# A change to a kernel

A Trainium2 kernel in Tile. Each change is traced through the code before it is run; then its result is given, and at the end why.

## The inputs

From the reference program:

~~~python
D_MODEL = 1024
BATCH = 1
SEQ = 512
DEPTH = 1
HEAD_DIM = 64
MEM_LEN = 256
GRID_W = 64
NA_HEADS = D_MODEL // (2 * HEAD_DIM)
NA_WIN_ROWS = 8
NA_WIN_COLS = 16
DIL_PAIRS = ((128, 1), (512, 4), (2048, 16))
DIL_GROUPS = len(DIL_PAIRS)
DIL_HEADS_PER_GROUP = D_MODEL // (4 * HEAD_DIM)
DIL_HEADS = DIL_GROUPS * DIL_HEADS_PER_GROUP
DIL_BLOCK = 128
MEM_HEADS = 4
T5_BUCKETS = 32
T5_MAX_DIST = 1024
N_GROUPS = 4
EXPERTS_PER_GROUP = 8
N_EXPERTS = N_GROUPS * EXPERTS_PER_GROUP
TOP_K = 2
D_EXPERT = D_MODEL // 2
MOE_BLOCK = 256
EPS = 1e-6
NEG_INF = -1e30
NA_W = NA_HEADS * HEAD_DIM
DIL_W = DIL_HEADS * HEAD_DIM
DIL_OUT_W = DIL_HEADS_PER_GROUP * HEAD_DIM
MEM_W = MEM_HEADS * HEAD_DIM
IN_COLS = 3 * NA_W + 3 * DIL_W + MEM_W
MIX_W = NA_W + DIL_OUT_W + MEM_W
IN_SPLITS = (NA_W, 2 * NA_W, 3 * NA_W, 3 * NA_W + DIL_W, 3 * NA_W + 2 * DIL_W, 3 * NA_W + 3 * DIL_W)
kernel_name = 'hybrid_natten_dilated_memory_hmoe_encoder'
_drawn_inputs = setup_inputs
def setup_inputs(seed: int = 0) -> dict:
    key = jax.random.key(seed)
    ks = jax.random.split(key, 18)
    f32 = jnp.float32
    def nrm(k, shape, sc):
        return jax.random.normal(k, shape, f32) * sc
    L = DEPTH
    return {
        'x': nrm(ks[0], (BATCH, SEQ, D_MODEL), 1.0),
        'mem': nrm(ks[1], (BATCH, MEM_LEN, D_MODEL), 1.0),
        'g_mix': 1.0 + nrm(ks[2], (L, D_MODEL), 0.02),
        'w_in': nrm(ks[3], (L, D_MODEL, IN_COLS), D_MODEL ** -0.5),
        'qk_gain': 1.0 + nrm(ks[4], (L, 3, 2, HEAD_DIM), 0.02),
        'na_rpb': nrm(ks[5], (L, NA_HEADS, 2 * NA_WIN_ROWS - 1, 2 * NA_WIN_COLS - 1), 0.1),
        't5_table': nrm(ks[6], (T5_BUCKETS, DIL_HEADS), 0.1),
        'g_mem': 1.0 + nrm(ks[7], (L, D_MODEL), 0.02),
        'w_mem_kv': nrm(ks[8], (L, D_MODEL, 2 * MEM_W), D_MODEL ** -0.5),
        'w_out': nrm(ks[9], (L, MIX_W, D_MODEL), MIX_W ** -0.5),
        'g_ffn': 1.0 + nrm(ks[10], (L, D_MODEL), 0.02),
        'w_r1': nrm(ks[11], (L, D_MODEL, N_GROUPS), D_MODEL ** -0.5),
        'b_r1': nrm(ks[12], (L, N_GROUPS), 0.01),
        'w_r2': nrm(ks[13], (L, D_MODEL, N_EXPERTS), D_MODEL ** -0.5),
        'b_r2': nrm(ks[14], (L, N_EXPERTS), 0.01),
        'w1': nrm(ks[15], (L, N_EXPERTS, D_MODEL, D_EXPERT), D_MODEL ** -0.5),
        'w3': nrm(ks[16], (L, N_EXPERTS, D_MODEL, D_EXPERT), D_MODEL ** -0.5),
        'w2': nrm(ks[17], (L, N_EXPERTS, D_EXPERT, D_MODEL), D_EXPERT ** -0.5),
    }
def setup_inputs(seed=0):
    import zlib
    import numpy as np
    out = dict(_drawn_inputs(seed))
    spreads = {}
    factors = {'g_mix': 3.76,
     'qk_gain': 4.464,
     'na_rpb': 2.933,
     't5_table': 3.163,
     'g_mem': 8.0,
     'b_r1': 23.648,
     'b_r2': 31.448,
     'g_ffn': 8.0}
    for name, (base, spread) in spreads.items():
        noise = np.random.default_rng([zlib.crc32(name.encode()), seed]).standard_normal(out[name].shape)
        drawn = base * np.exp(spread * noise) if base else spread * noise
        out[name] = jnp.asarray(drawn.astype(out[name].dtype))
    for name, factor in factors.items():
        out[name] = (out[name] * factor).astype(out[name].dtype)
    return out
~~~

## The kernel

This version passes the check below. Parts that the changes do not touch are left out, as marked.

~~~python
import math
from contextlib import ExitStack
import numpy as np
import concourse.bass as bass
import concourse.tile as tile
from concourse import mybir
from concourse.act_sets import SETS
from concourse.masks import make_identity
from concourse._compat import with_exitstack
F32 = mybir.dt.float32
F32R = mybir.dt.float32r
BF16 = mybir.dt.bfloat16
# ... lines 13 to 22 left out
KT = D // P
# ... lines 24 to 37 left out
def tile_encoder(ctx: ExitStack, tc, x, mem, g_mix, g_mem, g_ffk, w_in, w_kv, w_out, gains,
                 na_tab, dil_tab, w_r, b_r, w1, w3, w2, out):
    nc = tc.nc
    V = nc.vector
# ... lines 42 to 80 left out
    pts, lgs = [0], set()
# ... lines 82 to 124 left out
    def rstd_ops(st):
        return [
            ("V", 0.07, lambda: V.tensor_scalar(st[:, 1], st[:, 0], 1.0 / D, EPS, op0=ALU.mult, op1=ALU.add)),
            ("A", 0.1, lambda: nc.scalar.activation(st[:, 2], st[:, 1], AF.Ln)),
            ("A", 0.1, lambda: nc.scalar.activation(st[:, 2], st[:, 2], AF.Exp, scale=-0.5)),
            ("V", 0.07, lambda: V.tensor_mul(st[:, 3], st[:, 2], st[:, 2])),
            ("V", 0.07, lambda: V.tensor_mul(st[:, 3], st[:, 3], st[:, 1])),
            ("V", 0.07, lambda: V.tensor_scalar(st[:, 3], st[:, 3], -0.5, 1.5, op0=ALU.mult, op1=ALU.add)),
            ("V", 0.07, lambda: V.tensor_mul(st[:, 3], st[:, 3], st[:, 2])),
        ]
    def rstd_end(st):
        for _, _, op in rstd_ops(st):
# ... lines 137 to 140 left out
    for tag in [f"mix{a}{c}" for a in range(3) for c in "hl"] + [f"w{i}" for i in range(4, 2 * NW)] + ["mix3h", "mix3l"]:
# ... lines 142 to 155 left out
    class Group:
# ... lines 157 to 163 left out
        def load(self, parts=1):
            self.raw = granule("g", "wc").rearrange("p a (b c) -> p (a b) c", c=2 * P)
            src = self.src[:, self.col:self.col + 2 * P].rearrange("(k p) c -> p k c", p=P)
            for i in range(0, KT, KT // parts):
                ks = slice(i, i + KT // parts)
                nc.sync.dma_start(self.raw[:, ks], src[:, ks])
# ... lines 170 to 219 left out
    def qk_post(g, a, p, gi, order, rot, fac, dst):
# ... lines 221 to 228 left out
        V.tensor_reduce(w[:, 0], sq.rearrange("p (h d) -> p h d", d=64), axis=AX.X, op=ALU.add)
        while not rows_ready:
            yield
        V.tensor_scalar(w[:, 0], w[:, 0], rr(a), EPS, op0=ALU.mult, op1=ALU.add)
# ... lines 233 to 240 left out
        V.tensor_scalar(w[:, 2], w[:, 2], -0.5, 1.5, op0=ALU.mult, op1=ALU.add)
# ... lines 242 to 275 left out
        yield
        yield
        yield 1
        yield from pt_wait()
        q = pt("vtp")
        for i in range(4):
            nc.tensor.transpose(q[:, i * P:(i + 1) * P], vt[:, i * P:(i + 1) * P], ident)
        yield
        V.tensor_tensor(dst, q.rearrange("p (i c) -> p i c", c=P),
                        fac.unsqueeze(2).to_broadcast([P, 4, P]), op=ALU.mult)
        g.left -= 2
    def logits(qT, kT, q0, ks):
        lg = [bank(f"lg{j}", 1, f"lg{j}") for j in range(2)]
        for k0, n, c0 in ks:
            for j in range(2):
                nc.tensor.matmul(lg[j][:, c0:c0 + n], qT[j * 64:(j + 1) * 64, q0:q0 + P],
                                 kT[j * 64:(j + 1) * 64, k0:k0 + n], start=True, stop=True)
        return lg
    def softmax(lg, bias, lo, hi, pr, st, fill=True):
        if lo and fill:
            nc.gpsimd.memset(pr[:, :, 0:lo], 0.0)
        for j in range(2):
            if bias is not None:
                V.tensor_tensor_reduce(pr[:, j, lo:hi], lg[j][:, lo:hi], bias(j)[:, 0:hi - lo], 1.0, NEG,
                                       ALU.add, ALU.max, st[:, j, 0:1])
            else:
                V.tensor_reduce(st[:, j, 0:1], lg[j][:, lo:hi], axis=AX.X, op=ALU.max)
        V.tensor_scalar_mul(st[:, :, 1], st[:, :, 0], -1.0)
        for j in range(2):
            src = pr[:, j, lo:hi] if bias is not None else lg[j][:, lo:hi]
            nc.scalar.activation(pr[:, j, lo:hi], src, AF.Exp, bias=st[:, j, 1:2], accum_out=st[:, j, 2:3])
    def chunks(hi):
        return [(c, min(P, hi - c)) for c in range(0, hi, P)]
    def transpose_p(pr, cs):
        q = pt("pT")
        for j in range(2):
            for n, (c, w) in enumerate(cs):
                o = (j * len(cs) + n) * P
                nc.tensor.transpose(q[:w, o:o + P], pr[:, j, c:c + w], ident)
        return q
    def evict_p(q, cs):
        m = len(cs)
        sv = r2.tile([P, 4, P], F32, name="pTs", tag="pT", bufs=2)[:, 0:2 * m].rearrange("p (j c) q -> p j c q", c=m)
        qv = q[:, 0:2 * m * P].rearrange("p (j c q) -> p j c q", j=2, c=m)
        if all(w == P for c, w in cs):
            V.tensor_copy(sv, qv)
        else:
            for n, (c, w) in enumerate(cs):
                V.tensor_copy(sv[:w, :, n], qv[:w, :, n])
        return sv
    def pv(acc, sv, v, cs):
        for n, (c, w) in enumerate(cs):
            for j in range(2):
                nc.tensor.matmul(acc[j * 64:(j + 1) * 64, :], v(n, j)[:w, :], sv[:w, j, n, :],
                                 start=(n == 0), stop=(n == len(cs) - 1), skip_group_check=True)
    turn = [0]
    accs = {}
    live = [0]
    def acc_of(g):
        if g not in accs:
            accs[g] = bank("pv", 1, "acc")
        return accs[g]
    def ptile(name):
        live[0] += 1
        return r2.tile([P, 2, 256], F32, name=name, tag="pr", bufs=NPR)
    NPR = 4
    mixh, mixl, mixb = [None] * 8, [None] * 8, {}
    done_last = []
    def mix_tiles(k):
        t = granule("m", "mixm", F32R)
        for i in range(2):
            mixh[k // 2 * 2 + i], mixl[k // 2 * 2 + i] = t[:, 2 * i], t[:, 2 * i + 1]
    def mix_store(k, src, a=None):
        if k < 4:
            if a not in mixb:
                mixb[a] = [r1.tile([P, 4, P], F32R, name="mixb", tag=f"mix{a}{c}") for c in "hl"]
            h, l = [t[:, k] for t in mixb[a]]
        else:
            if mixh[k] is None:
                mix_tiles(k)
            h, l = (mixh[k], mixl[k]) if len(src.shape) == 2 else (by_col(mixh[k]), by_col(mixl[k]))
        nc.scalar.activation(h, src, AF.Copy)
        V.tensor_sub(l, src, h)
    def unit(g, place, a, qT, kT, ks, bias, lo, hi, v, vready, after, last, then=None):
        yield from lg_wait(0, 1)
        lg = logits(qT, kT, a * P, ks)
        yield -2
        pr = ptile("pr")
        st = r2.tile([P, 2, 4], F32, name="st", tag="st", bufs=6)
        softmax(lg, bias, lo, hi, pr, st)
        if then:
            then()
        yield
        yield 0
        V.reciprocal(st[:, :, 3], st[:, :, 2])
        for j in range(2):
            V.tensor_scalar_mul(pr[:, j, lo:hi], pr[:, j, lo:hi], st[:, j, 3:4])
        yield
        while not (vready() and turn[0] == g and pts[0] < NPT):
            yield
            yield
        q = transpose_p(pr, chunks(hi))
        live[0] -= 1
        yield 0
        sv = evict_p(q, chunks(hi))
        yield 3
        acc = acc_of(g)
        place = slice(place * P, (place + 1) * P)
        pv(acc[:, place], sv, v, chunks(hi))
        yield
        after(acc, place)
        if last:
            turn[0] += 1
    dt = granule("b", "dt")
    qTd, kTd = {}, {}
    dil = {}
    def dil_unit(hp, g, i, left):
        yield from lg_wait(0, 1)
        if g == 0:
            lo, hi = (64, 256) if i == 0 else (0, 192) if i == 3 else (0, 256)
            ks = [(384, 128, 0), (0, 64, 128)] if i == 3 else [(128 * i + lo, hi - lo, lo)]
            lg = logits(qTd[0][:, hp], kTd[0][:, hp], i * P, ks)
            yield -2
            if hp == 0:
                if i == 0:
                    dil["p"] = granule("m", "dp0")
                pr = dil["p"][:, i].rearrange("p (j c) -> p j c", j=2)
            else:
                if i % 2 == 0:
                    dil["p", i // 2] = r3.tile([P, 2, 2, 256], F32, name="dp0", tag=("qTm", "kvm")[i // 2])
                pr = dil["p", i // 2][:, i % 2]
            dil[hp, 0, i] = (pr, lo, hi)
            softmax(lg, lambda j: dt[:, 2 * hp + j, lo:hi], lo, hi, pr, dil[hp, "st"][:, i, 0], False)
        else:
            lg = [bank(f"lg{j}", 1, f"lg{j}") for j in range(2)]
            for w in range(2):
                for j in range(2):
                    hs = slice(j * 64, (j + 1) * 64)
                    nc.tensor.matmul(lg[j][:, w * P:(w + 1) * P], qTd[w + 1][hs, hp, i * P:(i + 1) * P],
                                     kTd[w + 1][hs, hp, i * P:(i + 1) * P], start=True, stop=True)
            yield -2
            pr = r1.tile([P, 2, 2, P], F32, name="dp1", tag=f"mix{2 * hp + i // 2}{'hl'[i % 2]}")
            dil[hp, 1, i] = pr
            st = dil[hp, "st"][:, i, 1:3]
            for w in range(2):
                for j in range(2):
                    V.tensor_tensor_reduce(pr[:, w, j], lg[j][:, w * P:(w + 1) * P], dt[:, 2 * hp + j, 256 + w * P:384 + w * P],
                                           1.0, NEG, ALU.add, ALU.max, st[:, w, j, 0:1])
            V.tensor_scalar_mul(st[:, :, :, 1], st[:, :, :, 0], -1.0)
            for w in range(2):
                for j in range(2):
                    nc.scalar.activation(pr[:, w, j], pr[:, w, j], AF.Exp, bias=st[:, w, j, 1:2], accum_out=st[:, w, j, 2:3])
        left[0] -= 1
    def dil_merge(hp, box):
        stt = dil[hp, "st"]
        yield
        cl = r2.tile([P, 4, 2, 2, 2], F32, name="cl", tag="nat", bufs=2)
        nat = r2.tile([P, 4, 2, 2, 2], F32, name="nat", tag="nat", bufs=2)
        for w in range(2):
            V.tensor_copy(cl[:, :, :, :, w], stt[:, :, 1:3, :, 2 * w])
        yield
        yield from pt_wait()
        q = pt("sT1")
        for j in range(4):
            nc.tensor.transpose(q[0:8, j * P:(j + 1) * P], cl[:, j].rearrange("p g h w -> p (g h w)"), ident)
        yield
        row = box_v["row"][0:8, :, 0:P]
        V.tensor_copy(row.rearrange("p i (s j) -> p i s j", j=4), q[0:8, :].rearrange("p (j i s) -> p i s j", j=4, i=4))
        yield
        yield from pt_wait()
        q = pt("sT2")
        for i in range(4):
            nc.tensor.transpose(q[:, i * 8:(i + 1) * 8], row[:, i], ident[0:8, 0:8])
        yield
        V.tensor_copy(nat.rearrange("p i g h w -> p (i g h w)"), q[:, 0:32])
        mg = [stt[:, :, 0, :, 0], nat[:, :, 0, :, 0], nat[:, :, 1, :, 0]]
        dg = [stt[:, :, 0, :, 2], nat[:, :, 0, :, 1], nat[:, :, 1, :, 1]]
        w = r2.tile([P, 6, 4, 2], F32, name="mrg", tag="mrg", bufs=2)
        V.tensor_max(w[:, 0], mg[0], mg[1])
        V.tensor_max(w[:, 0], w[:, 0], mg[2])
        for g in range(3):
            V.tensor_sub(w[:, 1 + g], mg[g], w[:, 0])
        nc.scalar.activation(w[:, 1:4], w[:, 1:4], AF.Exp)
        yield
        yield
        V.tensor_mul(w[:, 0], w[:, 1], dg[0])
        for g in (1, 2):
            V.tensor_mul(w[:, 4], w[:, 1 + g], dg[g])
            V.tensor_add(w[:, 0], w[:, 0], w[:, 4])
        V.reciprocal(w[:, 0], w[:, 0])
        for g in range(3):
            V.tensor_mul(w[:, 1 + g], w[:, 1 + g], w[:, 0])
# ... lines 468 to 474 stand in the diff
            nc.tensor.transpose(q[0:4, i * P:(i + 1) * P], al[:, i], ident)
        yield
        row2 = box_v["row"][0:4, :, 0:P]
        V.tensor_copy(row2, q[0:4, :].rearrange("p (s j) -> p j s", j=4))
        yield
        yield from pt_wait()
        q = pt("sT4")
        for j in range(4):
            nc.tensor.transpose(q[:, j * 4:(j + 1) * 4], row2[:, j], ident[0:4, 0:4])
        yield
        acl = r2.tile([P, 4, 2, 2], F32, name="acl", tag="acl", bufs=2)
        V.tensor_copy(acl.rearrange("p j g h -> p (j g h)"), q[:, 0:16])
        box.append((w, acl))
    def dil_pv(hp, g, i, box, turn_of, vready):
        yield 0
        w, acl = box[0]
        h0 = 2 * hp
        if g == 0:
            pr, lo, hi = dil[hp, 0, i]
            for j in range(2):
                V.tensor_scalar_mul(pr[:, j, lo:hi], pr[:, j, lo:hi], w[:, 1, i, j:j + 1])
        else:
            pr = dil[hp, 1, i]
            V.tensor_mul(pr, pr, acl[:, i].unsqueeze(3).to_broadcast([P, 2, 2, P]))
        yield
        while not (vready() and turn[0] == turn_of and pts[0] < NPT):
            yield
            yield
        if g == 0:
            cs = [(64, 64), (P, P)] if i == 0 else chunks(hi)
            q = transpose_p(pr, cs)
        else:
            q = pt("pT")
            for n in range(4):
                nc.tensor.transpose(q[:, n * P:(n + 1) * P], pr[:, n // 2, n % 2], ident)
        yield 0
        sv = evict_p(q, cs if g == 0 else chunks(256))
        yield 3
        acc = acc_of(turn_of)
        if g == 0:
            def v(c, j):
                h = h0 + j
                return box_v["e"][:, hp, j * 64:(j + 1) * 64] if i + c == 4 else box_v["d"][:, i + c, h * 64:(h + 1) * 64]
            pv(acc[:, i * P:(i + 1) * P], sv, v, cs)
        else:
            for w in range(2):
                for j in range(2):
                    o = 256 * (w + 1) + (h0 + j) * 64
                    nc.tensor.matmul(acc[j * 64:(j + 1) * 64, i * P:(i + 1) * P], box_v["d"][:, i, o:o + 64], sv[:, w, j],
                                     start=(w == 0), stop=(w == 1), skip_group_check=True)
        yield
        if i == 3 and g == 1:
            tmp = r3.tile([P, 512], F32, name="dtmp", tag="dtmp", bufs=1)
            nc.scalar.activation(by_tok(tmp).rearrange("p s j -> p j s"), acc.rearrange("p (j s) -> p j s", j=4), AF.Copy)
            dil[hp, "tmp"] = tmp
            turn[0] += 1
        if i == 3 and g == 0:
            tmp = dil[hp, "tmp"]
            V.tensor_add(tmp, tmp, acc)
            turn[0] += 1
            yield
            yield
            mix_store(4 + hp, by_row(tmp))
    def qk_tile(name, dt=F32):
        return big.tile([P, 2, S], dt, name=name, tag="qk", bufs=6)
    hTg = {c: [granule("h", f"hT{c}{j}", F32R) for j in range(2)] for c in "hl"}
    hT = {c: [g[:, k, :] for g in hTg[c] for k in range(4)] for c in "hl"}
    mT2 = {c: [r1.tile([P, 2, M], F32R, name=f"mT{c}{q}", tag=f"mix{q}{c}") for q in range(4)] for c in "hl"}
    mT = {c: [mT2[c][k // 2][:, k % 2, :] for k in range(KT)] for c in "hl"}
    fac = cst.tile([P, 5, 2, 4], F32, name="fac")
    box_v = {}
    def facs(kind):
        return [lambda a, i=i: fac[:, kind, i, a:a + 1] for i in range(2)]
    def qk(base, gi, order, rot, dd, key):
        def post(g, a, p):
            if key not in dd:
                dd[key] = qk_tile("qk")
                if base == QA:
                    na_prefetch(0)
                    na_prefetch(1)
# ... lines 555 to 581 left out
                box_v["a"] = big.tile([P, 4, 512], F32, name="va", tag="va")
            return v_turn(g, b, p, "col", fac[:, 3, 0], box_v["a"][:, :, (2 * n + b) * P:(2 * n + b + 1) * P])
        return Group(w_in, VA + 256 * n, post, dims=True)
    qTd, kTd, qTa, kTa = {}, {}, {}, {}
    gq = [qk(QD, 2, "cls" if w else "nat", False, qTd, w) for w in range(3)]
    gk = [qk(KD, 3, "cls" if w else "nat", w == 0, kTd, w) for w in range(3)]
    km, vm = Group(w_kv, 0, mem_k, steps=2, rows=mT), Group(w_kv, M, mem_v, steps=2, rows=mT)
    qm = Group(w_in, QM, mem_q)
    gv = [dil_v(w) for w in range(3)]
    aq = [qk(QA, 0, "col", False, qTa, n) for n in range(2)]
    ak = [qk(KA, 1, "col", True, kTa, n) for n in range(2)]
    av = [na_v(n) for n in range(2)]
    groups = [gq[0], gk[0], km, vm, qm, gq[1], gk[1], gq[2], gk[2], gv[0], gv[1], gv[2],
              aq[0], ak[0], av[0], aq[1], ak[1], av[1]]
    def room():
        return live[0] < NPR
    left = {0: [8], 1: [8]}
    boxes = {0: [], 1: []}
    TM, T12, T0, TA = (0, 1), (2, 4), (3, 5), (6, 7, 8, 8)
    def dil_logits(hp, g):
        for i in range(4):
            soft_q.append((lambda: gk[2 * g].done and (g == 1 or hp == 0 or turn[0] > TM[1]), dil_unit(hp, g, i, left[hp])))
    def mem_unit(hp, a):
        yield from unit(TM[hp], a, a, mm["q"][:, hp], mm["kv"][:, 0, hp], [(0, M, 0)], None, 0, M,
                        lambda c, j: mm["kv"][:, 1, c, (2 * hp + j) * 64:(2 * hp + j + 1) * 64], lambda: vm.done,
                        lambda acc, place: mix_store(6 + hp, acc) if a == 3 else None, a == 3)
    for hp in range(2):
        dil[hp, "st"] = r2.tile([P, 4, 3, 2, 4], F32, name="dst", tag="dst", bufs=2)
    dil_logits(0, 0)
    for hp in range(2):
        for a in range(4):
            soft_q.append((lambda: qm.done and km.done and room(), mem_unit(hp, a)))
    dil_logits(1, 0)
    for hp in range(2):
        dil_logits(hp, 1)
        out_q.append((lambda hp=hp: left[hp][0] == 0, dil_merge(hp, boxes[hp])))
        for g in (1, 0):
            for i in range(4):
                out_q.append((lambda hp=hp: bool(boxes[hp]),
                              dil_pv(hp, g, i, boxes[hp], (T12 if g else T0)[hp], lambda: all(g.done for g in gv))))
    nab = {}
    na_order = [(hp, a) for hp in range(2) for a in range(4)] + [(hp, a) for a in range(4) for hp in (2, 3)]
    def na_prefetch(n):
        if n < len(na_order) and n not in nab:
            hp, a = na_order[n]
            lo, hi = NA_KEYS[a]
            if not nab:
                box_v["b"] = rk.tile([P, 2, 2, 256], F32, name="nab", tag="G")
            nab[n] = box_v["b"][:, n % 2]
            nc.scalar.dma_start(nab[n][:, :, 0:hi - lo],
                                na_tab[2 * hp:2 * hp + 2, :, NA_COL[a]:NA_COL[a] + hi - lo].rearrange("h p c -> p h c"))
    def na_unit(n, hp, a):
        lo, hi = NA_KEYS[a]
        ks = [(384, 128, 0), (0, 64, 128)] if a == 3 else [(128 * a + lo, hi - lo, lo)]
        def after(acc, place):
            mix_store(hp, acc[:, place], a)
            if hp == 3:
                done_last.append(a)
        yield from unit(TA[hp], a if hp < 2 else a % 2 * 2 + hp - 2, a, qTa[hp // 2][:, hp % 2], kTa[hp // 2][:, hp % 2], ks,
                        lambda j: nab[n][:, j], lo, hi,
                        lambda c, j: box_v["a"][:, (a + c) % 4, (2 * hp + j) * 64:(2 * hp + j + 1) * 64], lambda: av[hp // 2].done,
                        after, a == 3 and hp != 2, lambda: na_prefetch(n + 2))
    for n, (hp, a) in enumerate(na_order):
        soft_q.append((lambda hp=hp: ak[hp // 2].done and room(), na_unit(n, hp, a)))
    st = r2.tile([P, 4, 4], F32, name="rst", tag="rst", bufs=2)
    def rows_turn(a):
        q = [bank(f"lg{j}", 1, "rT") if a % 2 else pt("rT") for j in range(2)]
        for k in range(KT):
            nc.tensor.transpose(q[k // 4][:, k % 4 * P:(k % 4 + 1) * P], x_sb[:, a, k * P:(k + 1) * P], ident)
        return q
    def rows_split(a, q, *others):
        others = list(others) + [lambda: None] * 4
        ts = []
        for j in range(2):
            t = r2.tile([P, 2, 256], F32, name="rt", tag="pr", bufs=NPR).rearrange("p a (b c) -> p (a b) c", c=P)
            V.tensor_tensor(t, q[j].rearrange("p (b c) -> p b c", c=P), gx[:, 4 * j:4 * j + 4].unsqueeze(2).to_broadcast([P, 4, P]),
                            op=ALU.mult)
            ts.append(t)
        hl = [[hTg[p][j][:, :, a * P:(a + 1) * P] for p in "hl"] for j in range(2)]
        for j in range(2):
# ... lines 662 to 668 stand in the diff
        if a >= 2:
            V.tensor_tensor_reduce(junk, x_sb[:, a], x_sb[:, a], 1.0, 0.0, ALU.mult, ALU.add, st[:, 0, a:a + 1])
        else:
            nc.scalar.activation(junk, x_sb[:, a], AF.Square, accum_out=st[:, 0, a:a + 1])
    rdr = drp.tile([S], F32, name="rdr")
    def fac_now():
        V.tensor_copy(fac[:, 0, 0], rstd_end(st))
        factor(0)
        rows_ready.append(True)
    def rows_late():
        yield
        q = rows_turn(2)
        yield
        rows_squares(2)
        rows_squares(3)
        rows_split(2, q)
        yield
        yield from lg_wait(0, 1)
        q = rows_turn(3)
        yield -1
        rows_split(3, q)
        fac_now()
        yield
        yield
        nc.scalar.dma_start(rdr.rearrange("(a p) -> p a", p=P), fac[:, 0, 0])
        for _ in range(4):
            yield
        nc.sync.dma_start(fac[:, 1, 0], rdr.rearrange("(s j) -> s j", j=4))
        nc.sync.dma_start(fac[:, 2, 0, 1:4], rdr[64:448].rearrange("(b p) -> p b", p=P))
        nc.sync.dma_start(fac[0:64, 2, 0, 0:1], rdr[448:512].rearrange("(p o) -> p o", o=1))
        for n, i, c, w in ((0, 0, 56, 8), (64, 0, 0, 8), (0, 1, 8, 16), (0, 2, 24, 16), (0, 3, 40, 16)):
            nc.sync.dma_start(fac[n:n + 8 * w, 3, 0, i:i + 1],
                                bass.AP(tensor=rdr.tensor, offset=rdr.offset + c, ap=[[1, w], [64, 8], [1, 1]]))
    def factor(n):
        V.scalar_tensor_tensor(fac[:, n, 1], fac[:, n, 0], 1.0 / 64, fac[:, n, 0], op0=ALU.mult, op1=ALU.mult)
    mem_sb = granule("m", "mem_sb")
    ms = [[mem_sb[:, 2 * a + f] for f in range(2)] for a in range(2)]
    def mem_rows():
        for _ in range(3):
            yield
            yield
        yield
        sm = r2.tile([P, 4, 4], F32, name="rst", tag="rst", bufs=2)
        for a in range(2):
            for f in range(2):
                junk = r2.tile([P, 512], BF16, name="junk", tag="pT", bufs=2)
                nc.scalar.activation(junk, ms[a][f], AF.Square, accum_out=sm[:, 0, 2 * f + a:2 * f + a + 1])
        for k in range(0, KT, 2):
            yield
            yield from pt_wait()
            q = pt("mTp")
            for j in range(2):
                for a in range(2):
                    nc.tensor.transpose(q[:, (2 * j + a) * P:(2 * j + a + 1) * P],
                                        ms[a][(k + j) // 4][:, (k + j) % 4 * P:((k + j) % 4 + 1) * P], ident)
            yield
            for j in range(2):
                s = q[:, j * M:(j + 1) * M]
                nc.scalar.activation(mT["h"][k + j], s, AF.Copy, scale=gm[:, k + j:k + j + 1])
                V.scalar_tensor_tensor(mT["l"][k + j], s, gm[:, k + j:k + j + 1], mT["h"][k + j], op0=ALU.mult, op1=ALU.subtract)
            if k == 2:
                V.tensor_add(sm[:, 0, 0:2], sm[:, 0, 0:2], sm[:, 0, 2:4])
                V.tensor_copy(fac[:, 4, 0, 0:2], rstd_end(sm[:, :, 0:2]))
                V.scalar_tensor_tensor(fac[:, 4, 1, 0:2], fac[:, 4, 0, 0:2], 1.0 / 64, fac[:, 4, 0, 0:2], op0=ALU.mult, op1=ALU.mult)
    def consts_late():
        yield
        nc.scalar.dma_start(wr, w_r.rearrange("(k p) c -> p k c", p=P))
        nc.scalar.dma_start(br, bass.AP(tensor=b_r.tensor, offset=b_r.offset, ap=[[0, P], [1, 36]]))
        nc.scalar.dma_start(gfk, g_ffk)
        yield
        yield
        yield
        yield
        V.tensor_tensor(wr, wr, gfk[:, 1].unsqueeze(2).to_broadcast([P, KT, 36]), op=ALU.mult)
    def load_x(*rows, n=1):
        for a in rows:
            for c in range(0, D, D // n):
                nc.sync.dma_start(x_sb[:, a, c:c + D // n], x[a * P:(a + 1) * P, c:c + D // n])
    q = pt("warm")
    for k in range(14):
# ... lines 749 to 786 left out
    def load_w(count=1):
        for _ in range(count):
# ... lines 789 to 795 left out
            if kind in BUFS:
                t = granule(kind, f"w{w}_{e}_{q}")
            else:
                t = rings[kind].tile([P, 4, 512], F32, name=f"w{w}_{e}_{q}", tag="ring" + kind, bufs=RING.count(kind))
# ... lines 800 to 901 left out
    def run_tasks():
# ... lines 903 to 910 left out
        while left:
            best = None
            for t in left:
                if all(d in end for d in t.deps):
# ... lines 915 to 918 left out
            _, t, at = best
# ... lines 920 to 929 left out
    def route():
# ... lines 931 to 938 left out
        def rows(a):
# ... lines 940 to 964 left out
            w = [task("V", 0.07, lambda: V.tensor_add(s[:, 0], sqs[:, a, 0:1], sqs[:, a, 1:2]), sq_done.get((a, 0)), sq_done.get((a, 1)))]
# ... lines 966 to 968 left out
            lgt = task("V", 0.17, lambda: V.scalar_tensor_tensor(lg[:, a], st["l"][:, 0:36], r, br, op0=ALU.mult, op1=ALU.add), rl, r_done)
            def high():
                if a < 3:
                    th[a], tl[a] = [qk_tile("th", F32R).rearrange("p a b -> p (a b)") for _ in range(2)]
# ... lines 973 to 989 left out
        def choose(a, lgt):
# ... lines 991 to 1010 left out
            t = v(0.11, lambda: V.tensor_tensor(fm().rearrange("p (g e) -> p g e", g=4), FL.rearrange("p (g e) -> p g e", g=4),
                                                bias().unsqueeze(2).to_broadcast([P, 4, 8]), op=ALU.add), t)
# ... lines 1013 to 1030 left out
                        Gs.append(G_tile())
                    V.tensor_scalar(Gs[0][:, a, j], places_, at[:, a, j:j + 1], None, op0=ALU.is_equal)
                G_last.append(v(0.2, slots, t))
            ge_ = v(0.07, lambda: V.tensor_scalar(ge(), G4, m(0), None, op0=ALU.subtract), t0)
            ge_ = task("A", 0.2, lambda: nc.scalar.activation(ge(), ge(), AF.Exp, accum_out=m(8)), ge_)
            e_ = v(0.07, lambda: V.tensor_sub(m(6), best()[:, 1:2], best()[:, 0:1]), best_)
            e_ = task("A", 0.1, lambda: nc.scalar.activation(m(6), m(6), AF.Exp), e_)
            g0 = v(0.1, lambda: V.tensor_scalar(g[:, 0:1], m(6), 1.0, m(8), op0=ALU.add, op1=ALU.mult), e_, ge_)
            g0 = v(0.07, lambda: V.reciprocal(g[:, 0:1], g[:, 0:1]), g0)
            g1 = v(0.07, lambda: V.tensor_mul(g[:, 1:2], g[:, 0:1], m(6)), g0)
            E, eng, slow = (V, "V", 1) if a in ON_DVE else (nc.gpsimd, "G", 2)
            def e(dur, fn, *deps):
                return task(eng, dur * slow, fn, *deps)
            c_ = e(0.1, lambda: E.tensor_add(C(), o[:, :, 0:16], o[:, :, 16:32]), o0, o1)
            def v0():
                t = (r3, r2)[a // 2].tile([P, S], F32R, name="val", tag=("vt", "pT")[a // 2], bufs=2)
                st["A"], st["v"] = t[:, 0:256].rearrange("p (k s) -> p k s", k=2), t[:, 256:352].rearrange("p (k v e) -> p k v e", k=2, v=3)
                E.tensor_scalar(st["v"][:, :, 0], C(), pos1[:, a:a + 1], None, op0=ALU.mult)
            v_ = e(0.17, v0, c_)
            vg = e(0.1, lambda: E.tensor_mul(Cg(), C(), g.unsqueeze(2).to_broadcast([P, 2, 16])), c_, g1)
            v1 = e(0.08, lambda: E.tensor_copy(st["v"][:, :, 1], Cg()), vg, v_)
            v2 = e(0.1, lambda: E.tensor_sub(st["v"][:, :, 2], Cg(), st["v"][:, :, 1]), v1)
            rc = task("A", 0.2, lambda: nc.scalar.activation(rank[:, a], st["q"], AF.Copy), rk_)
            t = [v(0.11, lambda k=k: V.tensor_tensor_reduce((d, fm)[k](), o[:, k], st["q"], 1.0, 0.0, ALU.mult, ALU.add, ps_()[:, k:k + 1]), rk_, t)
                 for k in range(2)]
            free_lg[a] = t[1]
            A_ = [e(0.24, lambda k=k: E.tensor_scalar(st["A"][:, k], places_, ps_()[:, k:k + 1], None, op0=ALU.is_equal), t[k], v_) for k in range(2)]
            def first_gather(i):
                if a == 0:
                    first_x.append(bank("pj", 2, "xq"))
                for k in (2 * i, 2 * i + 1):
                    for n, t in enumerate((th[a], tl[a])):
                        nc.tensor.matmul(first_x[i][:, (k % 2) * 256:(k % 2) * 256 + 256], t[:, k * P:(k + 1) * P], Gs[0][:, a],
                                         start=(a == 0 and k % 2 == 0 and n == 0), stop=(a == 3 and n == 1), skip_group_check=True)
            gt_ = None
            for i in range(2):
                gt_ = task("P", 0.43, lambda i=i: first_gather(i), *G_last[-2:], f_done[a, 0], x_got.get((a - 1, i)), last_p[0], gt_)
                x_got[a, i] = gt_
            def table():
                if a == 0:
                    tb[0] = bank("pv", 1, "tb")
                for k in range(2):
                    nc.tensor.matmul(tb[0][:, 0:48], st["A"][:, k], st["v"][:, k].rearrange("p v e -> p (v e)"),
                                     start=(a == 0 and k == 0), stop=(a == 3 and k == 1))
            tb_done[a] = task("P", 0.1, table, A_[1], A_[0], v2, tb_done.get(a - 1))
        for a, n in LISTED:
            block[0] = a
            def mm(a=a, n=n):
                wo_products(a, n, (0, 1, 2, 3))
                parts[a, n] = pos[n]
            p = task("P", 2.57, mm, *wop_prev[-2:-1], *last_p)
            last_p[:] = [p]
            x_done[a, n] = task("V", 0.6, lambda a=a, n=n: add_x(a, n, parts[a, n]), p)
            wop_prev.append(x_done[a, n])
            sq_done[a, n] = task("A", 0.62, lambda a=a, n=n: square(a, n), x_done[a, n])
        G_last = []
        for a in range(4):
            block[0] = a
            rows(a)
        task("P", 3.0, lambda: None, x_got[3, 1])
        run_tasks()
    ON_DVE = (3,)
    tab = small("tab", [P, 32])
    slot = small("slot", [P, 4, 16])
    gate = small("gate", [P, 16])
    tb = [None]
    def wo_post(a, n, p, last):
        yield 6
        sl = x1[:, a, n * 512:(n + 1) * 512]
        V.tensor_add(sl, sl, p)
        if last:
            junk = r3.tile([P, 512], BF16, name="junk", tag="dtmp", bufs=1)
            nc.scalar.activation(junk, sl, AF.Square, accum_out=sqs[:, a, n:n + 1])
    pos = {}
    def wo_products(a, n, ks):
        p = pos[n] = bank("pj", 2, "wop")
        for k in ks:
            h, l = wo_parts[n, k]
            mh, ml = [t[:, k] for t in mixb[a]] if k < 4 else (mixh[k][:, a * P:(a + 1) * P], mixl[k][:, a * P:(a + 1) * P])
            nc.tensor.matmul(p, mh, h, start=(k == ks[0]), stop=False)
            nc.tensor.matmul(p, mh, l, start=False, stop=False)
            nc.tensor.matmul(p, ml, h, start=False, stop=(k == ks[-1]))
    def ready(ks):
        return lambda: all(mixh[k] for k in ks)
    for n in range(2):
        for a in range(4):
            def products():
                wo_products(a, n, (4, 5, 6, 7))
                join(wo_post(a, n, pos[n], False))
            def before():
                for w, k in (((1, 4 + a),), ((0, a), (1, a)))[n]:
                    wo_split(w, k)
                if a == 3 and n == 0:
                    load_wo(1, 0)
                if a == 0 and n == 1:
                    load_w()
                if a == 3 and n == 1:
                    load_w(4)
            until(ready((4, 5, 6, 7)))
            step(products, before)
    for a, n in FIRST:
        def products():
            wo_products(a, n, (0, 1, 2, 3))
            join(wo_post(a, n, pos[n], True))
        until(lambda: a in done_last)
        step(products)
    until(lambda: not active)
    assert not soft_q and not out_q
    route()
    load_w(2)
    keep.close()
    moe = ExitStack()
    ring_ = moe.enter_context(tc.tile_pool(name="ringd", bufs=1, reuse_waits="tile"))
    for kind in "dejk":
        rings[kind] = ring_
        ring_.tile([P, 4, 512], F32, name="place", tag="ring" + kind)
    load_w(4)
    att_stack.close()
    wk_ = moe.enter_context(tc.tile_pool(name="wk", bufs=1, side="right", reuse_waits="tile"))
    rings["v"] = rings["w"] = wk_
    for tag, n, bufs in (("xT", 2, 6), ("u", 2, 1), ("uT", 2, 1), ("ringw", 8, 1), ("ringv", 8, 1)):
        for _ in range(bufs):
            wk_.tile([P, n * 256], F32, name="place", tag=tag, bufs=bufs)
    def scale_x(q, k0):
        xT = wk_.tile([P, 2, 2 * P], F32, name="xT", tag="xT", bufs=6)
        V.tensor_tensor(xT, q, gfk[:, 0, k0:k0 + 2].unsqueeze(2).to_broadcast([P, 2, 2 * P]), op=ALU.mult)
        return xT
    xT = [scale_x(q.rearrange("p (k s) -> p k s", k=2), 2 * i) for i, q in enumerate(first_x)]
    for a in range(4):
        V.tensor_scalar(slot[:, a], tb[0][:, 0:16], float(a * P), None, op0=ALU.subtract)
    V.tensor_copy(tab, tb[0][:, 16:48])
    V.tensor_add(gate, tab[:, 0:16], tab[:, 16:32])
    ps_stack.close()
    ps2 = moe.enter_context(tc.tile_pool(name="ps2", bufs=1, space=PS, reuse_waits="tile"))
    def trp(name):
        return ps2.tile([P, 4, P], F32, name=name, tag="tr", bufs=3)
    def one_hot(pr):
        ot = wk_.tile([P, 4, P], F32R, name="ot", tag="ot", bufs=2)
        V.tensor_tensor(ot, iota.unsqueeze(1).to_broadcast([P, 4, P]), slot[:, :, pr:pr + 1].to_broadcast([P, 4, P]), op=ALU.is_equal)
        return ot
    def spread(pr):
        G = G_tile()
        V.tensor_tensor(G, places_.unsqueeze(1).unsqueeze(1).to_broadcast([P, 4, 2, P]),
                        at[:, :, pr:pr + 2].unsqueeze(3).to_broadcast([P, 4, 2, P]), op=ALU.is_equal)
        return G
    def gather(G, k0):
        q = trp("xTp")
        for k in (k0, k0 + 1):
            for n, (t, a) in enumerate((t, a) for a in range(4) for t in (th, tl)):
                nc.tensor.matmul(q[:, 2 * (k - k0):2 * (k - k0) + 2, :], t[a][:, k * P:(k + 1) * P], G[:, a],
                                 start=(n == 0), stop=(n == 7))
        return scale_x(q.rearrange("p (k j) s -> p k (j s)", j=2), k0)
    def up_tile(w):
        return ps2.tile([P, F], F32, name=f"h{w}", tag="hy", bufs=2)
    def up_half(pr, w, q, p, between=()):
        for k in range(4 * q, 4 * q + 4):
            for h in range(2):
                o = pr % 2 * P + h * 64
                nc.tensor.matmul(p[h * 64:(h + 1) * 64, :], xT[k // 2][:, k % 2, o:o + 64], wt[pr, w, q, h][:, k % 4, :],
                                 start=(k == 0), stop=(k == KT - 1), skip_group_check=True)
            if k % 4 == 3:
                load_w(2)
            if k % 4 == 1 and between:
                between.pop(0)()
    def up(pr, w, between=()):
        p, between = up_tile(w), list(between)
        for q in range(2):
# ... lines 1198 to 1210 left out
    def leftover():
# ... lines 1212 to 1219 left out
        V.tensor_reduce(ovp, rank.rearrange("p a e -> p (a e)"), axis=AX.X, op=ALU.add)
# ... lines 1221 to 1267 left out
    def expert_out(pr, uT):
        ot = one_hot(pr)
        ys = [ps2.tile([P, 512], F32, name="y", tag="hy", bufs=2) for _ in range(2)]
        for q in range(2):
            for n, y in enumerate(ys):
# ... lines 1273 to 1277 left out
                if q:
                    yh, yl = [wk_.tile([P, 512], F32R, name="y" + c, tag="y" + c, bufs=2) for c in "hl"]
# ... lines 1280 to 1283 left out
    def last_out(pr, uT):
# ... lines 1285 to 1294 left out
        def gated(c0, n):
            yh, yl = [wk_.tile([P, 512], F32R, name="y" + c, tag="xT", bufs=6)[:, 0:n] for c in "hl"]
# ... lines 1297 to 1341 left out
    with tc.If(flag > 0):
        with tc.tile_pool(name="ov", bufs=1) as ov, tc.tile_pool(name="ovps", bufs=1, space=PS) as ovs:
            with tc.For_i(0, NE) as e:
# ... lines 1345 to 1350 left out
                for a in range(4):
# ... lines 1352 to 1376 left out
                    for n in range(2):
# ... lines 1378 to 1380 left out
                        V.scalar_tensor_tensor(o[:, n * 512:(n + 1) * 512], y, gv, o[:, n * 512:(n + 1) * 512],
                                               op0=ALU.mult, op1=ALU.add)
# ... lines 1383 to 1441 left out
~~~

## The check

Each version is built for the chip and then run in the instruction-level simulator with its race detector on. The run must end, and the outputs must be finite and agree with the reference within bounds. A version can fail by a data race, a semaphore race, a deadlock, NaN or inf, wrong values, a read of memory that it has not written, or a refusal by the build. The simulator fills memory that was never written with NaN and refuses most reads of bytes that still belong to an earlier tile. Tile gives a tile its slot at its first write; tiles of one tag take their slots in the order in which the code first writes them, while other ready work may be reordered; a deadlock over slots is found when the kernel is built. The race detector takes semaphore waits and drains, with what follows from them, as order. Queue order serves between TensorE's matmuls and transposes, except in the row-tile case below; on another engine it does not order a compute instruction's write after an earlier compute instruction's read, whatever the distance. It also counts as data races, when nothing orders them, two engines on one PSUM bank and 32-partition quadrant, reads included; two matmuls from different row tiles of one tiling mode into one bank and quadrant; and two Pool instructions in which different Q7 cores both read or both write the same 16 partitions, the cores being counted from each operand's start partition. A wait on an engine's compute instruction covers its earlier compute instructions. Most reads of SBUF or PSUM bytes last written under another tensor's name are refused, padding included.

## Change 1, to the kernel above

~~~diff
--- before.py
+++ after.py
@@ -468,7 +468,8 @@
         al = r2.tile([P, 4, 4], F32, name="al", tag="al", bufs=1)
         for g in range(2):
             V.tensor_copy(al[:, :, 2 * g:2 * g + 2], w[:, 2 + g])
-        yield
+        for _ in range(4):
+            yield
         yield from pt_wait()
         q = pt("sT3")
         for i in range(4):
@@ -662,7 +663,7 @@
             nc.scalar.activation(hl[j][0], ts[j], AF.Copy)
             others[j]()
         for j in range(2):
-            (nc.gpsimd if a else V).tensor_sub(hl[j][1], ts[j], hl[j][0])
+            V.tensor_sub(hl[j][1], ts[j], hl[j][0])
             others[2 + j]()
     def rows_squares(a):
         junk = r2.tile([P, D], BF16, name="junk", tag="pT", bufs=2)
~~~

### Trace

1. Diff.
   - Hunk 1 (`dil_merge`): between the two copies into `al` (tag "al", bufs=1, [P,4,4]) and the `pt("sT3")` transposes, one `yield` becomes four. No shape, index or tag changes.
   - Hunk 2 (`rows_split`): the low-part subtraction into `hl[j][1]` (a slice of an `hTl` granule, F32R) runs on VectorE for every `a`. Before, it ran on Pool for a = 1, 2, 3. It reads `ts[j]` (tag "pr") and `hl[j][0]`.

2. Hunk 1, what a yield does. `dil_merge` is a Python generator, so a yield emits nothing and only lets other generators emit first. Counting bare yields, sT1 follows 2, sT2 follows 4 and sT3 followed 8. With the change sT3 follows 11, its eviction 12, sT4 13 and the `acl` copy 14. The parity of sT3 and sT4 flips.

3. Does the flip break the transpose-bank count? `yield from pt_wait()` still stands directly before `q = pt("sT3")`, and no yield separates the two. `unit` and `dil_pv` loop on `pts[0] < NPT` in pairs of yields, which preserves their own parity. Where `pts` falls again is in lines left out. On the printed chain, an extra live bank would only make a later transpose wait for a slot. The copy that frees sT3 depends on the sT3 transposes and on `row2`, not on that later transpose. No cycle can be formed from these lines.

4. Can the second merge write `al` before sT3 of the first is emitted? There is a single slot. Queue order is merge(0), eight `dil_pv(0, ...)`, merge(1). Each `dil_pv(0, ...)` starts only under `bool(boxes[0])`, and `box.append((w, acl))` is the last line of merge(0). If the queue is served from its head (the server is left out), merge(1) starts after `al` of hp=0 was read. Even on a looser server, the write of the second `al` waits for the release of the first, and sT3 of hp=0 needs nothing from hp=1.

5. Does `row` or `row2` change under the longer gap? Both are views of `box_v["row"]`: partitions 0:8 written from sT1 and read by sT2, then partitions 0:4 written from sT3 and read by sT4. The second write covers row2[0:4, :, 0:P], exactly what `row2[:, j]` reads with four partitions. The allocation is left out. Write-after-read on it is tracked per tile, so the distance in emission plays no part.

6. Does the later `acl` harm its users or the shared tags? `dil_pv` unpacks `box[0]` only after the gate. The `dp1` tiles (tags mix0h to mix3l) are next taken by `mixb`, written from NA units whose `after` runs at turns 6, 7, 8. Those follow T12 = 2, 4 and T0 = 3, 5, because `turn[0]` rises only in `dil_pv` at i == 3. The delay moves turns but does not reorder them. For hp=1 the order is the same with turns 4 and 5. `until(ready((4, 5, 6, 7)))` still waits for `mixh`.

7. Hunk 2, legality. `V.tensor_sub(hl[j][1], ts[j], hl[j][0])` has three SBUF operands of shape [P,4,P], all starting at partition 0, so the two inputs share a quadrant; the two-quadrant hang in the Trainium skill's VectorE page does not arise. The a = 0 trip already issued this form with the same dtypes.

8. Hunk 2, order. For a = 2: V multiplies `q[j]` into `ts[j]`, ACT copies it into `hl[j][0]`, V subtracts. The subtract needs `hl[j][0]` from ACT and `ts[j]` from V itself; the VectorE page says the per-op DRAIN does not make a same-engine read-after-write safe. Both go through tiles, so Tile orders them. For a = 3 the next "pr" tiles wait on the V subtract and ACT copy instead of Pool. The matmul readers of `hTl` wait on V. Nothing here touches PSUM, so the move adds no bank partner.

9. Could V now block on ACT while ACT waits on V? The ACT copy needs only the V multiply of the same j, emitted before. For a = 2 the squares run on V and precede; `junk` has two slots. `fac_now` comes after the subtracts. No backward edge appears. Values are the same fp32 subtraction.

10. Weighing. The riskiest new access is the sT3 transpose in its shifted phase. It is closed by the adjacent `pt_wait` and by its eviction depending on nothing later; the unseen step loop leaves some doubt about a slot cycle. A pass is forecast, with deadlock the likeliest alternative.

Verdict before the run: it passes the check (chance of passing: 83 in 100).

### Result

The version read memory that it had not written, or went out of bounds.

~~~text
RuntimeError: Attempt to read data for sbuf tensor mixm_3228 (id: 341) accessed memory that's potentially conflicting with
  - dp0_923 (line 68, id: 119)
~~~

## Trying a fix

The message says that a read of mixm_3228 (id 341) met bytes still belonging to dp0_923 (id 119, its "line 68"). Both names are granules of kind "m". `mix_tiles(4)` makes one granule for k = 4 and 5 and fills `mixh[4]` and `mixh[5]` together, before `mix_store(5, ...)` writes the second half. `ready((4, 5, 6, 7))` tests only those entries, so hp = 0's store at turn 3 suffices, although hp = 1's comes after turn 5. `wo_products` then reads planes 2 and 3 unwritten; likely they still hold dp0 bytes. The three added yields before sT3 likely set it off, by moving hp = 1's store past this gate. One repair is to make the gate mean stored. Recording k in `mix_store` after both writes serves 4 to 7, including the pair 6 and 7, and keeps the yields.

~~~diff
--- before.py
+++ after.py
@@ -342,4 +342,5 @@
     mixh, mixl, mixb = [None] * 8, [None] * 8, {}
     done_last = []
+    mix_done = set()
     def mix_tiles(k):
         t = granule("m", "mixm", F32R)
@@ -357,4 +358,6 @@
         nc.scalar.activation(h, src, AF.Copy)
         V.tensor_sub(l, src, h)
+        if k >= 4:
+            mix_done.add(k)
     def unit(g, place, a, qT, kT, ks, bias, lo, hi, v, vready, after, last, then=None):
         yield from lg_wait(0, 1)
@@ -1113,5 +1116,5 @@
             nc.tensor.matmul(p, ml, h, start=False, stop=(k == ks[-1]))
     def ready(ks):
-        return lambda: all(mixh[k] for k in ks)
+        return lambda: all(k in mix_done for k in ks)
     for n in range(2):
         for a in range(4):
~~~

Every product over k = 4 to 7 is now emitted after both writes of each plane, so Tile sees the producer and the read finds mixm bytes. No tile or count changes. The gate opens later; `until` must keep serving the queues, as it already must for `done_last`. The risk left is a slot deadlock from products moving behind NA work, or another fault in the shifted order. Both rest on unprinted step lines and weigh less than the direct cure. Chance of passing: 85 in 100.

The patched version passed the check.

The run confirms that a gate that records stores cures the fault; it did not test which hunk set the fault off, and the patched version was not run on a chip. The patch cures the fault and keeps both hunks; it gives up emitting these products before all four stores. "Both names are granules" is too broad: for hp = 1 "dp0" names `r3` tiles, so the granule is the likely reading. "Both writes of each plane" is also loose: each plane takes one write, and it is each k that takes two, one to its high plane and one to its low plane.

## Why change 1 failed

The rule is that a read must be emitted after the write that it needs, since Tile cannot order a read behind a write not yet emitted. That such a read is refused comes from the check and the message. Before the change the pacing of the yields kept `mix_store(5, ...)` first. A chip would be harmed too: the emitted matmuls would take the old contents, giving wrong values (not run).

The trace in hindsight. Step 6 went wrong with its closing sentence, "`until(ready((4, 5, 6, 7)))` still waits for `mixh`". It took a non-None entry to mean stored data.

Its statement that `turn[0]` rises only in `dil_pv` is also false, since `unit` raises it when `last` is set; turns 2 to 5 do end only in `dil_pv`, so the order of turns that it drew still holds.

Step 6 also listed turns 3 and 5 for T0, the turns whose units store the pair (4, 5). Set beside the printed `mix_tiles`, they show a window in which product 5 counts as ready and is not, and hunk 1 lengthens work that must end before product 5 is stored. How close the passing pacing stood to it was not printed, so the hole was visible but not the certainty of falling in.

Step 10 then ranked a slot deadlock as the likeliest alternative, which neither the failing run nor the run of the patched version showed. Its choice of the sT3 transpose as the riskiest new access was wrong too: that transpose reads `al`, and the refused read was of a `mixm` granule. The yield counts in step 2 are right, and hunk 2 adds no yield and plays no visible part.

To carry over. When a change shifts when one of several interleaved generators emits its work, check that each readiness test downstream records the write itself; a list entry set for a whole pair by its first member does not.
